# A change to a kernel

A Trainium2 kernel in raw Bass. Each change is traced through the code before it is run; then its result is given, and at the end why.

## The inputs

From the reference program:

~~~python
D_MODEL = 1024
BATCH = 1
SEQ = 256
DEPTH = 1
GLA_HEADS = 4
GLA_DK = D_MODEL // 16
GLA_DV = D_MODEL // 8
GLA_LOWRANK = 16
GLA_TAU = 16.0
GLA_CHUNK = 64
MOBA_HEADS = 4
MOBA_DH = 128
MOBA_BLOCK = 256
MOBA_TOPK = 3
MOBA_QCHUNK = 32
NUM_BUCKETS = 32
MAX_DISTANCE = 128
MAX_EXACT = NUM_BUCKETS // 2
D_FF = 2816
FFN_RES = 0.5
EPS = 1e-6
N_MOD = 9
GLA_QK_W = GLA_HEADS * GLA_DK
GLA_V_W = GLA_HEADS * GLA_DV
MOBA_W = MOBA_HEADS * MOBA_DH
IN_SIZES = (GLA_QK_W, GLA_QK_W, GLA_V_W, GLA_LOWRANK, GLA_V_W, MOBA_W, MOBA_W, MOBA_W, D_MODEL, D_MODEL)
IN_WIDTH = sum(IN_SIZES)
DEPTH_2 = 2
HEAD_DIM = 64
CONV_CH = 256
CONV_WIDTH = 3
HGRN_HEADS = 4
HGRN_DK = 64
HGRN_DV = 64
HGRN_QK = HGRN_HEADS * HGRN_DK
HGRN_WIDTH = HGRN_HEADS * HGRN_DV
CHUNK = 64
FOX_HEADS = 8
FOX_WIDTH = FOX_HEADS * HEAD_DIM
Q_BLOCK = 128
MIX_WIDTH = CONV_CH + HGRN_WIDTH + FOX_WIDTH
MIX_IN = sum(MIX_IN_SIZES)
MASK_VALUE = -1e30
_drawn_inputs = setup_inputs
def setup_inputs(seed=0):
    out = dict(first_inputs(seed))
    for name, value in second_inputs(seed + 1).items():
        if name != "x":
            out[name + "_2"] = value
    return out
def setup_inputs(seed=0):
    import zlib
    import numpy as np
    out = dict(_drawn_inputs(seed))
    spreads = {}
    factors = {'b_ada': 4.005,
     'norm_ff1': 4.383,
     'norm_mix': 2.799,
     'b_gla_lr': 5.848,
     'gla_norm': 6.442,
     'norm_ff2': 4.536,
     'ffn1_norm_2': 3.597,
     'hgrn_out_gain_2': 8.0,
     'fox_q_gain_2': 8.0,
     'fox_k_gain_2': 8.0,
     'ffn2_norm_2': 5.39}
    for name, (base, spread) in spreads.items():
        noise = np.random.default_rng([zlib.crc32(name.encode()), seed]).standard_normal(out[name].shape)
        drawn = base * np.exp(spread * noise) if base else spread * noise
        out[name] = __import__('jax').numpy.asarray(drawn.astype(out[name].dtype))
    for name, factor in factors.items():
        out[name] = (out[name] * factor).astype(out[name].dtype)
    return out
~~~

## The kernel

This version passes the check below. Parts that the changes do not touch are left out, as marked.

~~~python
from contextlib import ExitStack
import concourse.bass as bass
from concourse import mybir
import numpy as np
F32 = mybir.dt.float32
F32R = mybir.dt.float32r
U8 = mybir.dt.uint8
ALU = mybir.AluOpType
ACT = mybir.ActivationFunctionType
AX_X = mybir.AxisListType.X
P = 128
T = 256
TT = T // P
D = 1024
KD = D // P
F = 2816
KF = F // P
RING = 4
# ... lines 19 to 26 left out
EPS = 1e-6
# ... lines 28 to 42 stand in the diff
ATT_HEADS = [4, 8, 8]
ATT_DH = [128, 64, 64]
ATT_FIRST = [10, 7, 7]
LIN_DV = [128, 64, 64]
Q_AT, K_AT = 4, 6
LIN_AT = [0, 2, 2]
def chunk_columns():
# ... lines 50 to 61 left out
    for layer in (1, 2):
        ffn(2 * layer)
        add(f"in{layer}", [SLOT] * len(MIX_CHUNKS))
# ... lines 65 to 72 stand in the diff
    n = 0
    names = sorted(FIRST, key=FIRST.get)
    for name in names:
        UNIT[name] = n
# ... lines 77 to 81 left out
FOLLOWS = {"down1": "up2", "down2": "in1", "out1": "up3", "down3": "up4", "down4": "in2", "out2": "up5"}
SPLITS = ["up0", "in0", "branch", "out0", "up1", "up2", "in1", "out1", "up3", "up4", "in2", "out2", "up5"]
# ... lines 84 to 109 left out
def build(nc, a, out):
    with ExitStack() as ctx:
        ctx.enter_context(nc.allow_non_contiguous_dma(reason="two vectors of a few elements"))
        def sb(name, shape, dt=F32):
            return ctx.enter_context(nc.sbuf_tensor(name, shape, dt))
        def sem(name):
            return ctx.enter_context(nc.semaphore(name))
        raw = sb("raw", [P, RING, SLOT])
        early = ExitStack()
        ada_early = early.enter_context(nc.sbuf_tensor("ada_early", [P, KD, 2 * D], F32))
        early.close()
# ... lines 121 to 129 stand in the diff
        work = sb("work", [P, 4, T])
        silu, hid = work[:, 0:2], work[:, 2:4]
        gate_up = work[:].rearrange("p (a b) t -> p a b t", a=2)
        dec = work[:].rearrange("p (a b) t -> p a b t", a=2)
        f8 = work[0:8]
# ... lines 135 to 141 stand in the diff
        qz = in_turn[:].rearrange("p (a t) -> p a t", t=T)
        const = sb("const", [P, C_N])
        ones = sb("ones", [P, P])
        vec_a = sb("vec_a", [P, P])
# ... lines 146 to 150 left out
        eps = sb("eps", [P, 1])
# ... lines 152 to 166 left out
        st_max = sb("st_max", [P, 2, 8])
# ... lines 168 to 173 left out
        hidden = ExitStack()
        hhi = hidden.enter_context(nc.sbuf_tensor("hhi", [P, KF, T], F32R))
# ... lines 176 to 181 stand in the diff
        gat = sb("gat", [P, 20, T])
        lq, lk = gat[:, 16:18], gat[:, 18:20]
        mask_in = gat[:].rearrange("p a t -> p (a t)")[:, 0:(len(LEVELS) - 1) * P]
# ... lines 185 to 187 left out
        xqk = sb("xqk", [P, 2, 2, T])
        cross = sb("cross", [P, 4, P])
        prob = sb("prob", [P, 384])
        prob_t = sb("prob_t", [P, 384])
        psum = [ctx.enter_context(nc.psum_tensor(f"bank{i}", [P, 512], F32)) for i in range(4)]
        wide = ctx.enter_context(nc.psum_tensor("wide", [P, 1024], F32))
        ps_score = ctx.enter_context(nc.psum_tensor("ps_score", [P, 512], F32))
        ps_turn = ctx.enter_context(nc.psum_tensor("ps_turn", [P, 512], F32))
        acc = psum[0:2]
# ... lines 197 to 206 left out
        chunk_used = sem("chunk_used")
        evacuated = sem("evacuated")
# ... lines 209 to 235 left out
        uhi_ready = sem("uhi_ready")
        ulo_ready = sem("ulo_ready")
        mixed = sem("mixed")
        pe_glr, dve_glr, pe_z = sem("pe_glr"), sem("dve_glr"), sem("pe_z")
# ... lines 240 to 245 stand in the diff
        diffs, decays = sem("diffs"), sem("decays")
        xqk_ready, level_ready, level_taken = sem("xqk_ready"), sem("level_ready"), sem("level_taken")
        lin_ready, lin_taken = sem("lin_ready"), sem("lin_taken")
        lin_sq, lin_stat, lin_rms = sem("lin_sq"), sem("lin_stat"), sem("lin_rms")
        gate_sig = sem("gate_sig")
        f_ready, f_taken, f_log, negc_ready = sem("f_ready"), sem("f_taken"), sem("f_log"), sem("negc_ready")
        scores_ready, max_ready, exp_ready = sem("scores_ready"), sem("max_ready"), sem("exp_ready")
        prob_ready, prob_turned, prob_t_ready = sem("prob_ready"), sem("prob_turned"), sem("prob_t_ready")
        att_ready, att_taken = sem("att_ready"), sem("att_taken")
# ... lines 255 to 260 left out
        A_GLAN, A_BGL, A_HG, A_FQ, A_FK = 112, 113, 115, 117, 119
# ... lines 262 to 272 left out
        for at, name in ((A_HG, "hgrn_out_gain_2"), (A_FQ, "fox_q_gain_2"), (A_FK, "fox_k_gain_2")):
# ... lines 274 to 304 left out
        def next_gain(name):
            if name == "down1":
                return gain_f[:]
            return norm_gain(FOLLOWS[name])[0] if name in FOLLOWS else None
        def tiles_of(tile, m, it=0, per=0):
            if isinstance(it, int):
                return tile[:, m]
            return tile[:, bass.ds(it * per + m, 1)].rearrange("p a t -> p (a t)")
        def column(tile, m, it=0, per=0):
# ... lines 314 to 318 left out
        def kview(tile, slot, k, width):
            return tile[:, slot, 0:k * width].rearrange("p (k c) -> p k c", k=k)
        def score_bank(m, t):
            return ps_mod if m and t % 2 else ps_score
# ... lines 323 to 415 left out
        def _(pool):
# ... lines 417 to 474 left out
            def level_scale(m, l):
# ... lines 476 to 478 left out
                pool.wait_ge(decays, m * (len(LEVELS) - 1) + l + 1)
                if l >= 2:
                    pool.wait_ge(level_ready, m * len(LEVELS) + l - 1)
                nc.gpsimd.tensor_tensor(xl, halves(lk, s)[0], dl, ALU.mult)
# ... lines 483 to 489 stand in the diff
                    return vec_b[:, at:at + 1]
# ... lines 491 to 496 left out
                nc.gpsimd.tensor_tensor(y, y, b_, ALU.mult).then_inc(conv_ready, 1)
# ... lines 498 to 511 stand in the diff
                        level_diffs(m, l)
                if m:
                    conv(m)
            def affine(name, dst):
                g, b = norm_gain(name)
                i = STATS.index(name)
                for kk in range(4):
                    pool.wait_ge(scaled, 4 * i + kk + 1)
# ... lines 520 to 551 left out
        def _(act):
# ... lines 553 to 558 left out
            def split_ahead(n, it=0):
                if n + HI_LEAD < len(COLS):
                    split_hi(n + HI_LEAD, it)
            def split_u(name, ready, at):
                for kk in range(4):
                    act.wait_ge(ready, at + kk + 1)
                    nc.scalar.copy(uhi[:, 2 * kk:2 * kk + 2], u[:, 2 * kk:2 * kk + 2]).then_inc(uhi_ready, 2)
            def root_of_mean(name):
                i = STATS.index(name)
                act.wait_ge(stat, i + 1 + (i > 2))
                w = T if i < 3 else T + TT
                nc.scalar.activation(rstd[:, 0:w], ps_stat[:, 0:w], ACT.Sqrt, bias=eps[:], scale=1.0 / D).then_inc(rms, 1)
# ... lines 571 to 579 stand in the diff
                nc.scalar.activation(rstd_f, ps_stat[:, 0:T], ACT.Sqrt, bias=eps[:], scale=1.0 / D).then_inc(rms_f, 1)
                act.wait_ge(mean_f, 1)
                nc.scalar.activation(rstd[:, 0:T], sumsq_f, ACT.Sqrt, bias=eps[:], scale=1.0 / D).then_inc(rms_f, 1)
            def ffn(i):
                n0, e0 = seg(f"up{i}")
                def step(t, it=0):
                    dst = tiles_of(hhi, t, it, RING)
                    if i < 2:
                        act.wait_ge(chunk_used, it * RING + RING + n0 + t + 1)
                        nc.scalar.activation(silu[:, t % 2], acc[(e0 + t) % 2][:, 0:T], ACT.Silu).then_inc(silu_ready, 1)
# ... lines 590 to 592 left out
                    else:
# ... lines 594 to 598 left out
                        nc.scalar.copy(dst, pair[:, 1]).then_inc(hhi_ready, 1)
                up_turns(act, i, step)
                n0, e0 = seg(f"down{i}")
                g = next_gain(f"down{i}")
                def down(t, it=0):
                    split_ahead(n0 + t, it)
                    if t % 2 and g is not None:
                        gained_hi(g, e0 + t // 2, t // 2, it, 2, 2)
                with act.Fori(0, 2 * KD // RING - 1) as it:
                    for t in range(RING):
# ... lines 609 to 621 stand in the diff
                            act.wait_ge(evacuated, 2 + e0 + 1)
                        link(nc.scalar.activation(t_, z, ACT.Abs))
                        link(nc.scalar.activation(t_, t_, ACT.Exp, scale=-1.0))
                        if m:
                            link(nc.scalar.activation(gat[:, 12:14], z, ACT.Exp, scale=-1.0))
                        nc.scalar.activation(l_, t_, ACT.Ln, bias=1.0).then_inc(l_ready, 1)
                        if m:
                            for hp in range(2):
                                j = 2 * (m - 1) + hp
                                ins = nc.scalar.activation(gat[:, 14 + hp], gat[:, 12 + hp], ACT.Ln, bias=1.0,
                                                           scale=lb[:, j:j + 1])
                            ins.then_inc(l_ready, 1)
                            act.wait_ge(f_taken, m)
# ... lines 635 to 641 stand in the diff
                        c = 2 * (m - 1) + (s == K_AT + 1)
                        for half_, ps in enumerate((ps_turn, ps_score)):
                            act.wait_ge(qk_summed, 2 * c + half_ + 1)
                            link(nc.scalar.activation(qk_sq[:, 2 * half_:2 * half_ + 2],
# ... lines 646 to 698 stand in the diff
                          a["x"][0].rearrange("(a p) d -> p a d", p=P)).then_inc(x_in, 16)
# ... lines 700 to 702 left out
            nc.scalar.activation(c_act[:], vec_a[:, A_C:A_C + 8], ACT.Silu).then_inc(c_ready, 1)
            act.wait_ge(lb_in, 1)
            nc.scalar.activation(lbt[:, 4:8], lbt[:, 0:4], ACT.Exp).then_inc(lb_exp, 1)
# ... lines 706 to 731 left out
        def _(dve):
            link = Chain(dve, dve_done)
            def split_lo(n, it=0):
                cols = COLS[n]
                dve.wait_ge(hi_ready, it * RING + n + 1)
                nc.vector.tensor_tensor(wlo[:, n % RING, 0:cols], raw[:, n % RING, 0:cols],
                                        whi[:, n % RING, 0:cols].bitcast(F32), ALU.subtract).then_inc(lo_ready, 1)
            def split_ahead(n, it=0):
                if n + LO_LEAD < len(COLS):
                    split_lo(n + LO_LEAD, it)
            def split_u(name):
                q = SPLITS.index(name)
                for kk in range(4):
                    s = slice(2 * kk, 2 * kk + 2)
# ... lines 746 to 756 stand in the diff
                link(nc.vector.reciprocal(rstd[:, 0:T], rstd[:, 0:T]))
                for kk in range(4):
                    s = slice(2 * kk, 2 * kk + 2)
# ... lines 760 to 765 left out
            def scale_of(name):
                dve.wait_ge(rms, STATS.index(name) + 1)
# ... lines 768 to 899 left out
            def level_take(m, l):
                dve.wait_ge(level_ready, m * len(LEVELS) + l + 1)
                if m == 0 and l == 1:
                    dve.wait_ge(intra_clear, 1)
                if l == 0:
                    ins = nc.vector.tensor_copy(cross[:], wide[:].rearrange("p (a b c) -> p a b c", b=2, c=P)[:, :, 0])
                else:
                    ins = nc.vector.copy_predicated(intra[:], level_mask[:, l - 1].unsqueeze(1).to_broadcast([P, 8, P]),
                                                    wide[:].rearrange("p (a c) -> p a c", c=P))
                ins.then_inc(level_taken, 1)
            def softmax(m, t):
                c = sum(ATT_HEADS[:m]) + t
                st = st_max[:, t % 2]
                ps = score_bank(m, t)
                dve.wait_ge(scores_ready, c + 1)
                nc.vector.reduce_max(st[:, 0:1], ps[:, 0:P], AX_X)
                link(nc.vector.reduce_max(st[:, 1:2], ps[:, P:3 * P], AX_X))
                nc.vector.tensor_scalar(st[:, 2:4], st[:, 0:2], -1.0, None, ALU.mult).then_inc(max_ready, 1)
                dve.wait_ge(exp_ready, 2 * c + 2)
                link(nc.vector.reciprocal(st[:, 6:8], st[:, 4:6]))
                nc.vector.tensor_scalar(prob[:, 0:P], prob[:, 0:P], st[:, 6:7], None, ALU.mult)
                nc.vector.tensor_scalar(prob[:, P:3 * P], prob[:, P:3 * P], st[:, 7:8], None, ALU.mult
                                        ).then_inc(prob_ready, 1)
            def prob_take(m, t):
                c = sum(ATT_HEADS[:m]) + t
                dve.wait_ge(prob_turned, c + 1)
                nc.vector.tensor_copy(prob_t[:], ps_turn[:, 0:3 * P]).then_inc(prob_t_ready, 1)
            def att_take(m, t):
                c = sum(ATT_HEADS[:m]) + t
                dve.wait_ge(att_ready, c + 1)
                if m == 0:
                    ins = nc.vector.tensor_copy(u[:, 4 + t], ps_stat[:, T:2 * T])
                else:
                    q = slice(64 * (t % 2), 64 * (t % 2) + 64)
                    ins = nc.vector.tensor_copy(u[q, 4 + t // 2], ps_stat[q, T:2 * T])
                ins.then_inc(att_taken, 1)
# ... lines 936 to 952 left out
            def take(m, s):
# ... lines 954 to 974 left out
                elif kind == "f":
                    ins = v.tensor_tensor(dst, ps, by_token(2), ALU.mult)
                else:
# ... lines 978 to 994 stand in the diff
                                                ).then_inc(f_taken, 1)
                    if m == 0 and s == 1:
                        dve.wait_ge(pe_z, 1)
                        for hp in range(2):
# ... lines 999 to 1039 stand in the diff
                    for t in range(KD):
                        split_ahead(n0 + t)
                        ps = acc[(e0 + t) % 2]
                        dve.wait_ge(chunk_used, RING + n0 + t + 1)
                        nc.vector.tensor_tensor(u[:, t], ps[:, 0:T], gat[:, 4 + t], ALU.mult)
                        ins = nc.vector.tensor_tensor(silu[:, t % 2], ps[:, T:2 * T], gat[:, 12 + t], ALU.mult)
                        ins.then_inc(evacuated, 1)
                        dve.wait_ge(evacuated, 2 + e0 + t + 1)
                        ins = nc.vector.tensor_tensor(u[:, t], u[:, t], silu[:, t % 2], ALU.add)
                        if t % 2:
                            ins.then_inc(mixed, 1)
# ... lines 1051 to 1057 left out
                for t in range(4):
                    split_ahead(n0 + t)
                    dve.wait_ge(chunk_used, RING + n0 + t + 1)
# ... lines 1061 to 1069 left out
                                                      h[:, 2 * t:2 * t + 2], ALU.add)
# ... lines 1071 to 1078 stand in the diff
                nc.vector.memset(tile[:], value).then_inc(set_up, 1)
            dve.wait_ge(turned_a, 1)
            nc.vector.tensor_copy(vec_a[:, 0:A_ROWS], ps_score[:, 0:A_ROWS])
# ... lines 1082 to 1146 left out
            for c in range(TT * KD // 4):
                dve.wait_ge(out_turned, c + 1)
                nc.vector.tensor_copy(u[:].rearrange("p k t -> p (k t)")[:, c * 512:(c + 1) * 512],
                                      wide[:, c % 2 * 512:(c % 2 + 1) * 512]).then_inc(out_taken, 1)
        @block.tensor
        def _(pe):
            mm = nc.tensor.matmul
            def three(dst, wh, wl, xh, xl, first, last):
                mm(dst, wh, xh, start=first, stop=False)
                mm(dst, wh, xl, start=False, stop=False)
                return mm(dst, wl, xh, start=False, stop=last)
            def chunk_in(n, it=0):
# ... lines 1159 to 1177 stand in the diff
                        mm(d, uhi[:, k, c], vh[:, k], start=k == 0, stop=False)
                        mm(d, uhi[:, k, c], vl[:, k], start=False, stop=False)
                        ins = mm(d, ulo[:, k, c], vh[:, k], start=False, stop=k == KD - 1)
                return ins
# ... lines 1182 to 1201 left out
            def ffn(i):
                n0, e0 = seg(f"up{i}")
                waits = KD * SPLITS.index(f"up{i}")
                def step(t, it=0):
                    if i == 0 and t % KD == KD - 1:
# ... lines 1207 to 1214 stand in the diff
                with pe.Fori(0, 2 * KD // RING, wide_) as it:
                    for t in range(wide_ * RING):
                        if i == 0 and t == 1:
                            group_sum(2, it)
                        m, side = t // 2, t % 2
# ... lines 1220 to 1222 left out
                        if t < 2:
                            pe.wait_ge(hlo_ready, KF * i + KF // 2 * (side + 1))
# ... lines 1225 to 1267 left out
            def lin_norm(m):
                pe.wait_ge(lin_sq, m + 1)
                w = LIN_DV[m] * 4 // P
                xs = xqk[:].rearrange("p a b t -> p (a b t)")
                for j in range(w // 2):
                    ins = mm(wide[:, j * 512:(j + 1) * 512], ones[:] if m == 0 else same_head,
                             xs[:, j * 512:(j + 1) * 512], start=True, stop=True)
                ins.then_inc(lin_stat, 1)
# ... lines 1276 to 1295 left out
            def att_turn(m, t):
                c = sum(ATT_HEADS[:m]) + t
                pe.wait_ge(prob_ready, c + 1)
                if c:
                    pe.wait_ge(prob_t_ready, c)
                for j in range(3):
                    ins = nc.tensor.transpose(ps_turn[:, j * P:(j + 1) * P], prob[:, j * P:(j + 1) * P], ident)
                ins.then_inc(prob_turned, 1)
            def att_out(m, t):
                c = sum(ATT_HEADS[:m]) + t
                dh = ATT_DH[m]
                pe.wait_ge(prob_t_ready, c + 1)
                if c:
                    pe.wait_ge(att_taken, c)
                vals = [av[:, tt, t * dh:(t + 1) * dh] for tt in range(TT)]
                r = slice(0, P) if m == 0 else slice(64 * (t % 2), 64 * (t % 2) + 64)
                dst = ps_stat[r, T:2 * T]
# ... lines 1313 to 1318 stand in the diff
                    pe.wait_ge(qk_squared, 2 * c + half_ + 1)
                    mm(ps[:], same_head, qk_sq[:].rearrange("p k t -> p (k t)")[:, 512 * half_:512 * half_ + 512],
# ... lines 1321 to 1327 stand in the diff
                    for k in range(KD):
                        ins = mm(ps_stat[0:GLR_N, T:2 * T], wlr[:, k], u[:, k], start=k == 0, stop=k == KD - 1)
                    ins.then_inc(pe_glr, 1)
                else:
                    pe.wait_ge(wff_ready, 2)
# ... lines 1333 to 1371 stand in the diff
                    for t in range(KD):
                        chunk_in(n0 + t)
                        bank_free(e0 + t)
# ... lines 1375 to 1390 stand in the diff
            nc.tensor.transpose(ps_score[:, 0:A_ROWS], stage[0:A_ROWS, 0], const[0:A_ROWS, C_IDENT:C_IDENT + A_ROWS])
# ... lines 1392 to 1454 left out
~~~

## The check

Each version is built for the chip and then run in the instruction-level simulator with its race detector on. The run must end, and the outputs must be finite and agree with the reference within bounds. A version can fail by a data race, a semaphore race, a deadlock, NaN or inf, wrong values, a read of memory that it has not written, or a refusal by the build. The simulator fills memory that was never written with NaN and refuses most reads of bytes that still belong to an earlier tile.

## Change 1, to the kernel above

~~~diff
--- before.py
+++ after.py
@@ -28,15 +28,15 @@
 NEG = -1e30
 LEVELS = [128, 64, 32, 16, 8, 4, 2, 1, 0]
 MAX_EXACT, NUM_BUCKETS, MAX_DISTANCE = 16, 32, 128
-LIN_FIRST = 3
+LIN_FIRST = [3, 2, 2]
 TAU = 16.0
 GLA_CHUNKS = [("lq", 0, "f"), ("lk", 256, "f"), ("lv0", 512, "t"), ("lv1", 768, "t"),
               ("aq0", 1552, "f"), ("aq1", 1808, "f"), ("ak0", 2064, "f"), ("ak1", 2320, "f"),
               ("av0", 2576, "t"), ("av1", 2832, "t"), ("g0", 1040, "f"), ("g2", 1296, "f")] + \
              [(f"g{4 + 2 * i}", 3088 + 256 * i, "f") for i in range(8)]
 MIX_CHUNKS = [("g8", 1024, "f"), ("lq", 768, "f"), ("aq0", 1792, "f"), ("aq1", 2048, "f"),
-              ("ak0", 2304, "f"), ("ak1", 2560, "f"), ("lv0", 1280, "t"), ("av0", 2816, "t"), ("av1", 3072, "t"),
-              ("g4", 0, "f"), ("g6", 512, "f"), ("g12", 256, "f"), ("g0", 1536, "f")]
+              ("ak0", 2304, "f"), ("ak1", 2560, "f"), ("av0", 2816, "t"), ("g4", 0, "f"), ("av1", 3072, "t"),
+              ("g6", 512, "f"), ("g12", 256, "f"), ("lv0", 1280, "t"), ("g0", 1536, "f")]
 GLR_AT, GLR_N = 1024, 16
 FF_AT, FF_N = 3328, 8
 IN_CHUNKS = [GLA_CHUNKS, MIX_CHUNKS, MIX_CHUNKS]
@@ -65,8 +65,13 @@
         add(f"out{layer}", [SLOT] * 4)
         ffn(2 * layer + 1)
     return cols, first
-def mixer_steps(m):
-    return max(len(IN_CHUNKS[m]), LIN_FIRST + len(LEVELS) + 2, ATT_FIRST[m] + ATT_HEADS[m] + 3)
+def att_slot(m, s, side):
+    if m == 0:
+        return s - ATT_FIRST[m] if side else None
+    return 2 * (s - ATT_FIRST[m]) + side
+STEPS = [len(chunks) for chunks in IN_CHUNKS]
+LIN_OUT = [13, 12, 12]
+PAIRS = [[0, 1, 2, 3], [2, 3, 0, 1], [2, 3, 0, 1]]
 COLS, FIRST = chunk_columns()
 UNIT = {}
 def count_units():
@@ -121,9 +126,6 @@
         whi = sb("whi", [P, RING, SLOT], F32R)
         wlo = sb("wlo", [P, RING, SLOT], F32R)
         h = sb("h", [P, KD, T])
-        place_of_u = ExitStack()
-        uhi_2 = place_of_u.enter_context(nc.sbuf_tensor("uhi_2", [P, KD, T], F32R))
-        place_of_u.close()
         u = sb("u", [P, KD, T])
         uhi = sb("uhi", [P, KD, T], F32R)
         ulo = sb("ulo", [P, KD, T], F32R)
@@ -135,7 +137,7 @@
         glr = work[0:GLR_N, 2]
         toe_row = work[0:4, 0:2].rearrange("p a t -> p (a t)")[:, 0:384]
         place_of_in_turn = ExitStack()
-        ulo_2 = place_of_in_turn.enter_context(nc.sbuf_tensor("ulo_2", [P, KD, T], F32R))
+        mix_lo = place_of_in_turn.enter_context(nc.sbuf_tensor("mix_lo", [P, KD, T], F32R))
         place_of_in_turn.close()
         in_turn = sb("in_turn", [P, 2 * PIECE])
         ada_raw = in_turn[:].rearrange("p (a c) -> p a c", a=2)
@@ -176,6 +178,9 @@
         hlo = hidden.enter_context(nc.sbuf_tensor("hlo", [P, KF, T], F32R))
         hidden.close()
         lv = sb("lv", [P, TT, 512])
+        place_of_aq_ak = ExitStack()
+        mix_hi = place_of_aq_ak.enter_context(nc.sbuf_tensor("mix_hi", [P, KD, T], F32R))
+        place_of_aq_ak.close()
         aq = sb("aq", [P, 4, T])
         ak = sb("ak", [P, 4, T])
         av = sb("av", [P, TT, 512])
@@ -240,6 +245,7 @@
         z_ready = sem("z_ready")
         bcum_ready = sem("bcum_ready")
         conv_ready, qz_clear = sem("conv_ready"), sem("qz_clear")
+        lin_mixed = sem("lin_mixed")
         stat_f, rms_f, mean_f = sem("stat_f"), sem("rms_f"), sem("mean_f")
         l_ready = sem("l_ready")
         kexp_in, kexp_out = sem("kexp_in"), sem("kexp_out")
@@ -483,7 +489,7 @@
                 nc.gpsimd.tensor_tensor(xr, halves(lq, s)[1], dr, ALU.mult).then_inc(xqk_ready, 1)
             def conv(m):
                 x_, c_, b_, y, tmp = gat[:, 4:6], gat[:, 6:8], gat[:, 12:14], u[:, 0:2], gat[:, 10:12]
-                pool.wait_ge(evacuated, 2 + UNIT[f"in{m}"] + len(MIX_CHUNKS) - 1)
+                pool.wait_ge(evacuated, 2 + UNIT[f"in{m}"] + [name for name, _, _ in MIX_CHUNKS].index("g12") + 1)
                 link(nc.gpsimd.tensor_tensor(x_, x_, c_, ALU.mult))
                 def tap(w, hp):
                     at = B_CONV + 6 * (m - 1) + 2 * w + hp
@@ -498,14 +504,14 @@
             def mixer(m):
                 if m:
                     nc.gpsimd.memset(in_turn[:], 0.0).then_inc(qz_clear, 1)
-                for s in range(mixer_steps(m)):
+                for s in range(STEPS[m]):
                     if m == 0 and s == 2:
                         pool.wait_ge(mod_ready, 2 * (4 + 2))
                         nc.gpsimd.memset(intra[:], 0.0).then_inc(intra_clear, 1)
                     if m == 0 and s < KD - 1:
                         ada_load(5 * KD + 2 + 2 * s)
                         ada_load(5 * KD + 3 + 2 * s)
-                    l = s - LIN_FIRST
+                    l = s - LIN_FIRST[m]
                     if 1 <= l < len(LEVELS):
                         level_scale(m, l - 1)
                     if 0 <= l < len(LEVELS) - 1:
@@ -571,9 +577,9 @@
             def norm(name):
                 root_of_mean(name)
                 split_u(name, u_ready, 4 * STATS.index(name))
-            def gained_hi(g, e, k, it=0, per=0, per_e=0, dst=uhi):
+            def gained_hi(g, e, k, it=0, per=0, per_e=0):
                 act.wait_ge(evacuated, it * per_e + 2 + e + 1)
-                nc.scalar.activation(tiles_of(dst, k, it, per), tiles_of(h, k, it, per), ACT.Identity,
+                nc.scalar.activation(tiles_of(uhi, k, it, per), tiles_of(h, k, it, per), ACT.Identity,
                                      scale=column(g, k, it, per)).then_inc(uhi_ready, 1)
             def final_norms():
                 act.wait_ge(stat_f, 1)
@@ -609,13 +615,41 @@
                         down(t, it)
                 for t in range(2 * KD - RING, 2 * KD):
                     down(t)
+            def att_exp(m, t):
+                if t is None or not 0 <= t < ATT_HEADS[m]:
+                    return
+                c = sum(ATT_HEADS[:m]) + t + 1
+                act.wait_ge(max_ready, c)
+                if c > 1:
+                    act.wait_ge(prob_turned, c - 1)
+                for j, (lo, hi) in enumerate(((0, P), (P, 3 * P))):
+                    nc.scalar.activation(prob[:, lo:hi], score_bank(m, t)[:, lo:hi], ACT.Exp,
+                                         bias=st_max[:, t % 2, 2 + j:3 + j],
+                                         accum_out=st_max[:, t % 2, 4 + j:5 + j]).then_inc(exp_ready, 1)
+            def lin_root(m, xs, w):
+                act.wait_ge(lin_stat, m + 1)
+                link(nc.scalar.activation(xs, wide[:, 0:w * T].rearrange("p (k t) -> p k t", t=T), ACT.Ln, bias=eps[:],
+                                          scale=1.0 / LIN_DV[m]))
+                nc.scalar.activation(xs, xs, ACT.Exp, scale=-0.5).then_inc(lin_rms, 1)
+            def split_mixed_hi(m, pairs=range(4)):
+                for kk in pairs:
+                    if m and kk == 0:
+                        act.wait_ge(conv_ready, m)
+                    elif kk < 2:
+                        act.wait_ge(lin_mixed, m + 1)
+                    else:
+                        act.wait_ge(att_taken, sum(ATT_HEADS[:m + 1]))
+                    nc.scalar.copy(mix_hi[:, 2 * kk:2 * kk + 2], u[:, 2 * kk:2 * kk + 2]).then_inc(uhi_ready, 2)
             def mixer(m):
                 n0, e0 = seg(f"in{m}")
-                steps = len(IN_CHUNKS[m])
-                last = mixer_steps(m)
+                steps = STEPS[m]
                 z, t_, l_ = gat[:, 8:10], gat[:, 4:6], gat[:, 6:8]
-                for s in range(last):
-                    if s == 2:
+                w = LIN_DV[m] * 4 // P
+                lin = u[:, LIN_AT[m]:LIN_AT[m] + w]
+                xs = xqk[:].rearrange("p a b t -> p (a b) t")[:, 0:w]
+                ds = dec.rearrange("p a b t -> p (a b) t")[:, 0:w]
+                for s in range(steps):
+                    if s == LIN_FIRST[m] - 1:
                         if m == 0:
                             act.wait_ge(z_ready, 1)
                         else:
@@ -635,7 +669,7 @@
                             link(nc.scalar.activation(f8[:, 1], f8[:, 0], ACT.Abs))
                             link(nc.scalar.activation(f8[:, 1], f8[:, 1], ACT.Exp, scale=-1.0))
                             nc.scalar.activation(f8[:, 2], f8[:, 1], ACT.Ln, bias=1.0).then_inc(f_log, 1)
-                    if m and s == LIN_FIRST:
+                    if m and s == LIN_FIRST[m]:
                         act.wait_ge(kexp_in, m)
                         nc.scalar.activation(lk, t_, ACT.Exp, scale=-1.0).then_inc(kexp_out, 1)
                     if m and s in (Q_AT + 1, K_AT + 1):
@@ -646,53 +680,46 @@
                                                       ps[:].rearrange("p (a t) -> p a t", a=2), ACT.Ln, bias=eps[:],
                                                       scale=1.0 / ATT_DH[m]))
                         nc.scalar.activation(qk_sq[:], qk_sq[:], ACT.Exp, scale=-0.5).then_inc(qk_root, 1)
-                    l = s - LIN_FIRST
+                    l = s - LIN_FIRST[m]
                     if 0 <= l < len(LEVELS) - 1:
                         c = m * (len(LEVELS) - 1) + l + 1
                         act.wait_ge(diffs, c)
                         nc.scalar.activation(dec[:, l % 2], dec[:, l % 2], ACT.Exp,
                                              scale=1.0 / TAU if m == 0 else 1.0).then_inc(decays, 1)
-                    t = s - ATT_FIRST[m]
-                    if 0 <= t < ATT_HEADS[m]:
-                        c = sum(ATT_HEADS[:m]) + t + 1
-                        act.wait_ge(max_ready, c)
-                        act.wait_ge(prob_turned, c - 1) if c > 1 else None
-                        for j, (lo, hi) in enumerate(((0, P), (P, 3 * P))):
-                            ins = nc.scalar.activation(prob[:, lo:hi], score_bank(m, t)[:, lo:hi], ACT.Exp,
-                                                       bias=st_max[:, t % 2, 2 + j:3 + j],
-                                                       accum_out=st_max[:, t % 2, 4 + j:5 + j])
-                            ins.then_inc(exp_ready, 1)
+                    for side in range(2):
+                        att_exp(m, att_slot(m, s, side))
+                        if side == 0 and s == LIN_OUT[m] + (m == 0):
+                            act.wait_ge(lin_taken, m + 1)
+                            nc.scalar.activation(xs, lin, ACT.Square).then_inc(lin_sq, 1)
                     if s < steps:
                         split_ahead(n0 + s)
-                w = LIN_DV[m] * 4 // P
-                lin = u[:, LIN_AT[m]:LIN_AT[m] + w]
-                xs = xqk[:].rearrange("p a b t -> p (a b) t")[:, 0:w]
-                ds = dec.rearrange("p a b t -> p (a b) t")[:, 0:w]
-                act.wait_ge(lin_taken, m + 1)
-                nc.scalar.activation(xs, lin, ACT.Square).then_inc(lin_sq, 1)
-                act.wait_ge(lin_stat, m + 1)
-                link(nc.scalar.activation(xs, wide[:, 0:w * T].rearrange("p (k t) -> p k t", t=T), ACT.Ln, bias=eps[:],
-                                          scale=1.0 / LIN_DV[m]))
-                nc.scalar.activation(xs, xs, ACT.Exp, scale=-0.5).then_inc(lin_rms, 1)
-                nc.scalar.activation(ds, gat[:, 0:w], ACT.Sigmoid).then_inc(gate_sig, 1)
+                    if m == 0 and s == LIN_OUT[m] + 2:
+                        nc.scalar.activation(ds, gat[:, 0:w], ACT.Sigmoid).then_inc(gate_sig, 1)
+                        lin_root(m, xs, w)
+                    if m == 0 and s == STEPS[m] - 2:
+                        split_mixed_hi(m)
                 if m == 0:
+                    act.wait_ge(evacuated, 2 + e0 + steps)
                     nc.scalar.activation(gat[:, 4:20], gat[:, 4:20], ACT.Sigmoid).then_inc(gate_sig, 1)
-                if m:
-                    act.wait_ge(conv_ready, m)
-                split_u(f"y{m}", mixed, 4 * (m + (m > 0)))
+                else:
+                    split_mixed_hi(m, PAIRS[m][:2])
+                    act.wait_ge(evacuated, 2 + e0 + steps)
+                    nc.scalar.activation(ds, gat[:, 0:w], ACT.Sigmoid).then_inc(gate_sig, 1)
+                    split_mixed_hi(m, PAIRS[m][2:3])
+                    lin_root(m, xs, w)
+                    split_mixed_hi(m, PAIRS[m][3:])
                 if m == 0:
                     n0 = FIRST["branch"]
                     for t in range(KD):
                         split_ahead(n0 + t)
-                    act.wait_ge(chunk_used, RING + FIRST["out0"])
-                    split_u("merged", mixed, 4)
+                    split_u("merged", mixed, 0)
                 n0, e0 = seg(f"out{m}")
                 g = next_gain(f"out{m}")
                 for t in range(4):
                     split_ahead(n0 + t)
                     if g is not None:
                         for k in (2 * t, 2 * t + 1):
-                            gained_hi(g, e0 + t, k, dst=uhi_2)
+                            gained_hi(g, e0 + t, k)
             for dst, src in small_loads:
                 act.dma_start(dst, src).then_inc(small, 16)
             act.dma_start(u[:].rearrange("p k t -> p (k t)").rearrange("p (a d) -> p a d", a=TT),
@@ -746,11 +773,11 @@
                     dve.wait_ge(uhi_ready, KD * q + 2 * kk + 2)
                     nc.vector.tensor_tensor(ulo[:, s], u[:, s], uhi[:, s].bitcast(F32), ALU.subtract
                                             ).then_inc(ulo_ready, 2)
-            def gained_lo(q, g, k, it=0, per=0, hi=uhi, dst=ulo):
+            def gained_lo(q, g, k, it=0, per=0):
                 dve.wait_ge(uhi_ready, it * per + KD * q + k + 1)
-                nc.vector.scalar_tensor_tensor(out=tiles_of(dst, k, it, per), in0=tiles_of(h, k, it, per),
+                nc.vector.scalar_tensor_tensor(out=tiles_of(ulo, k, it, per), in0=tiles_of(h, k, it, per),
                                                scalar=column(g, k, it, per),
-                                               in1=tiles_of(hi, k, it, per).bitcast(F32),
+                                               in1=tiles_of(uhi, k, it, per).bitcast(F32),
                                                op0=ALU.mult, op1=ALU.subtract).then_inc(ulo_ready, 1)
             def scale_u(name):
                 dve.wait_ge(rms, STATS.index(name) + 1)
@@ -978,17 +1005,44 @@
                     for tt in range(TT):
                         ins = v.tensor_scalar(dst[:, tt], ps[:, tt], rstd[:, T + tt:T + tt + 1], None, ALU.mult)
                 ins.then_inc(evacuated, 1)
+            def att_phase(m, t):
+                if t is None:
+                    return
+                if 3 <= t < ATT_HEADS[m] + 3:
+                    att_take(m, t - 3)
+                if 2 <= t < ATT_HEADS[m] + 2:
+                    prob_take(m, t - 2)
+                if 0 <= t < ATT_HEADS[m]:
+                    softmax(m, t)
+            def lin_gate(m, lin, xs, ds):
+                at = A_GLAN if m == 0 else A_HG + m - 1
+                dve.wait_ge(gate_sig, [1, 3, 4][m])
+                link(nc.vector.tensor_tensor(ds, ds, gat[:, 0:LIN_DV[m] * 4 // P], ALU.mult))
+                dve.wait_ge(lin_rms, m + 1)
+                link(nc.vector.scalar_tensor_tensor(out=lin, in0=lin, scalar=vec_a[:, at:at + 1], in1=xs,
+                                                    op0=ALU.mult, op1=ALU.mult))
+                nc.vector.tensor_tensor(lin, lin, ds, ALU.mult).then_inc(lin_mixed, 1)
+            def split_mixed_lo(m, pairs):
+                q = SPLITS.index("branch" if m == 0 else f"out{m}")
+                for kk in pairs:
+                    c = slice(2 * kk, 2 * kk + 2)
+                    dve.wait_ge(uhi_ready, KD * q + 2 * PAIRS[m].index(kk) + 2)
+                    nc.vector.tensor_tensor(mix_lo[:, c], u[:, c], mix_hi[:, c].bitcast(F32), ALU.subtract
+                                            ).then_inc(ulo_ready, 2)
             def mixer(m):
                 n0, e0 = seg(f"in{m}")
-                steps = len(IN_CHUNKS[m])
-                for s in range(mixer_steps(m)):
+                w = LIN_DV[m] * 4 // P
+                lin = u[:, LIN_AT[m]:LIN_AT[m] + w]
+                xs = xqk[:].rearrange("p a b t -> p (a b) t")[:, 0:w]
+                ds = dec.rearrange("p a b t -> p (a b) t")[:, 0:w]
+                for s in range(STEPS[m]):
                     if m == 0 and s < KD:
                         ada_sum(5 * KD + 2 * s)
                         ada_sum(5 * KD + 2 * s + 1)
                     if m == 0 and s == 0:
                         dve.wait_ge(pe_glr, 1)
                         nc.vector.tensor_copy(glr, ps_stat[0:GLR_N, T:2 * T]).then_inc(dve_glr, 1)
-                    if m and s == 1:
+                    if m and s == 0:
                         dve.wait_ge(f_ready, m)
                         link(nc.vector.tensor_tensor(f8[:, 0], ps_score[0:8, 0:T], rstd[0:8, 0:T], ALU.mult))
                         nc.vector.tensor_scalar(f8[:, 0], f8[:, 0], fbias[:, m - 1:m], None, ALU.add
@@ -999,41 +1053,32 @@
                             ins = nc.vector.tensor_scalar(gat[:, 8 + hp], wide[:, hp * T:(hp + 1) * T],
                                                           vec_a[:, A_BGL + hp:A_BGL + hp + 1], None, ALU.add)
                         ins.then_inc(z_ready, 1)
-                    if s == LIN_FIRST:
+                    if s == LIN_FIRST[m]:
                         log_gates(m)
-                    l = s - LIN_FIRST
-                    if 2 <= l < len(LEVELS) + 2:
-                        level_take(m, l - 2)
                     if m and s in (Q_AT, K_AT):
                         dve.wait_ge(evacuated, 2 + e0 + s)
                         qk_square(m, aq if s == Q_AT else ak)
                     if m and s in (Q_AT + 1, K_AT + 1):
                         qk_norm(m, s == K_AT + 1)
-                    t = s - ATT_FIRST[m] - 1
-                    if 2 <= t < ATT_HEADS[m] + 2:
-                        att_take(m, t - 2)
-                    if 1 <= t < ATT_HEADS[m] + 1:
-                        prob_take(m, t - 1)
-                    t += 1
-                    if 0 <= t < ATT_HEADS[m]:
-                        softmax(m, t)
-                    if s < steps:
-                        split_ahead(n0 + s)
-                        take(m, s)
-                w = LIN_DV[m] * 4 // P
-                lin = u[:, LIN_AT[m]:LIN_AT[m] + w]
-                xs = xqk[:].rearrange("p a b t -> p (a b) t")[:, 0:w]
-                ds = dec.rearrange("p a b t -> p (a b) t")[:, 0:w]
-                dve.wait_ge(lin_ready, m + 1)
-                nc.vector.tensor_copy(lin, wide[:, 0:w * T].rearrange("p (k t) -> p k t", t=T)).then_inc(lin_taken, 1)
-                at = A_GLAN if m == 0 else A_HG + m - 1
-                dve.wait_ge(lin_rms, m + 1)
-                link(nc.vector.scalar_tensor_tensor(out=lin, in0=lin, scalar=vec_a[:, at:at + 1], in1=xs,
-                                                    op0=ALU.mult, op1=ALU.mult))
-                dve.wait_ge(gate_sig, [1, 3, 4][m])
-                link(nc.vector.tensor_tensor(ds, ds, gat[:, 0:w], ALU.mult))
-                nc.vector.tensor_tensor(lin, lin, ds, ALU.mult).then_inc(mixed, 4)
-                split_u("branch" if m == 0 else f"out{m}")
+                    for side in range(2):
+                        att_phase(m, att_slot(m, s, side))
+                        if side == 0 and s == LIN_OUT[m] + (m == 0):
+                            dve.wait_ge(lin_ready, m + 1)
+                            nc.vector.tensor_copy(lin, wide[:, 0:w * T].rearrange("p (k t) -> p k t", t=T)
+                                                  ).then_inc(lin_taken, 1)
+                    take(m, s)
+                    l = s - LIN_FIRST[m] - 1
+                    if 0 <= l < len(LEVELS):
+                        level_take(m, l)
+                    split_ahead(n0 + s)
+                    if m == 0 and s == LIN_OUT[m] + 2:
+                        lin_gate(m, lin, xs, ds)
+                    if m == 0 and s == STEPS[m] - 2:
+                        split_mixed_lo(m, range(4))
+                if m:
+                    split_mixed_lo(m, PAIRS[m][:3])
+                    lin_gate(m, lin, xs, ds)
+                    split_mixed_lo(m, PAIRS[m][3:])
                 if m == 0:
                     n0, e0 = seg("branch")
                     dve.wait_ge(gate_sig, 2)
@@ -1071,8 +1116,7 @@
                     ins.then_inc(evacuated, 1)
                     if m:
                         for k in (2 * t, 2 * t + 1):
-                            gained_lo(SPLITS.index(FOLLOWS[f"out{m}"]), next_gain(f"out{m}"), k,
-                                      hi=uhi_2, dst=ulo_2)
+                            gained_lo(SPLITS.index(FOLLOWS[f"out{m}"]), next_gain(f"out{m}"), k)
             dve.sem_inc(lo_ready, RING)
             dve.sem_inc(evacuated, 2)
             for tile, value in ((ones, 1.0), (eps, EPS), (zero8, 0.0), (half8, 0.5)):
@@ -1159,19 +1203,19 @@
                 pe.wait_ge(lo_ready, it * RING + RING + n + 1)
             def bank_free(e, it=0, per=1):
                 pe.wait_ge(evacuated, it * per + e + 1)
-            def feature_tiles(n, dst, tiles, width, kt, waits=None, x=(uhi, ulo)):
+            def feature_tiles(n, dst, tiles, width, kt, waits=None):
                 vh, vl = kview(whi, n % RING, KD, width), kview(wlo, n % RING, KD, width)
-                for j in range(tiles):
+                for j in tiles:
                     c = slice(j * P, (j + 1) * P)
                     for k in range(kt):
                         if waits is not None and j == 0 and k % 2 == 0:
                             pe.wait_ge(ulo_ready, waits + k + 2)
-                        ins = three(dst[:, j * T:(j + 1) * T], vh[:, k, c], vl[:, k, c], x[0][:, k], x[1][:, k],
+                        ins = three(dst[:, j * T:(j + 1) * T], vh[:, k, c], vl[:, k, c], uhi[:, k], ulo[:, k],
                                     k == 0, k == kt - 1)
                 return ins
-            def token_tiles(n, dst):
+            def token_tiles(n, dst, tiles):
                 vh, vl = kview(whi, n % RING, KD, 256), kview(wlo, n % RING, KD, 256)
-                for tt in range(TT):
+                for tt in tiles:
                     c = slice(tt * P, (tt + 1) * P)
                     for k in range(KD):
                         d = dst[:, tt * 256:(tt + 1) * 256]
@@ -1207,8 +1251,8 @@
                         group_sum(t // KD, it)
                     chunk_in(n0 + t, it)
                     bank_free(e0 + t, it, RING)
-                    feature_tiles(n0 + t, acc[(e0 + t) % 2], 2, 2 * P, KD, waits if t == 0 else None,
-                                  (uhi_2, ulo_2) if i in (3, 5) else (uhi, ulo)).then_inc(chunk_used, 1)
+                    feature_tiles(n0 + t, acc[(e0 + t) % 2], range(2), 2 * P, KD, waits if t == 0 else None
+                                  ).then_inc(chunk_used, 1)
                 up_turns(pe, i, step)
                 n0, e0 = seg(f"down{i}")
                 wide_ = 2 if i == 0 else 1
@@ -1313,6 +1357,15 @@
                 mm(dst[:, 0:P], vals[0], prob_t[:, 0:P], start=True, stop=True)
                 mm(dst[:, P:T], vals[0], prob_t[:, P:2 * P], start=True, stop=False)
                 mm(dst[:, P:T], vals[1], prob_t[:, 2 * P:3 * P], start=False, stop=True).then_inc(att_ready, 1)
+            def att_phase(m, t):
+                if t is None:
+                    return
+                if 0 <= t < ATT_HEADS[m]:
+                    att_scores(m, t)
+                if 1 <= t < ATT_HEADS[m] + 1:
+                    att_turn(m, t - 1)
+                if 2 <= t < ATT_HEADS[m] + 2:
+                    att_out(m, t - 2)
             def qk_stat(m, j):
                 c = 2 * (m - 1) + j
                 for half_, ps in enumerate((ps_turn, ps_score)):
@@ -1321,7 +1374,6 @@
                        start=True, stop=True).then_inc(qk_summed, 1)
             def mixer(m):
                 n0, e0 = seg(f"in{m}")
-                steps = len(IN_CHUNKS[m])
                 waits = KD * SPLITS.index(f"in{m}")
                 pe.wait_ge(ulo_ready, waits + KD)
                 if m == 0:
@@ -1333,39 +1385,37 @@
                     for k in range(KD):
                         ins = mm(ps_score[0:FF_N, 0:T], wff[:, m - 1, k], h[:, k], start=k == 0, stop=k == KD - 1)
                     ins.then_inc(f_ready, 1)
-                for s in range(mixer_steps(m)):
+                for s in range(STEPS[m]):
                     if m == 0 and s in (0, 4, 8):
                         group_sum(4 + s // 4)
-                    if s < steps:
-                        n = n0 + s
-                        chunk_in(n)
-                        bank_free(e0 + s)
-                        dst = acc[(e0 + s) % 2]
+                    chunk_in(n0 + s)
+                    bank_free(e0 + s)
+                    dst = acc[(e0 + s) % 2]
+                    for side in range(2):
                         if IN_CHUNKS[m][s][2] == "t":
-                            ins = token_tiles(n, dst)
+                            ins = token_tiles(n0 + s, dst, [side])
                         else:
-                            ins = feature_tiles(n, dst, 2, 256, KD)
-                        ins.then_inc(chunk_used, 1)
+                            ins = feature_tiles(n0 + s, dst, [side], 256, KD)
+                        if side:
+                            ins.then_inc(chunk_used, 1)
+                        att_phase(m, att_slot(m, s, side))
+                        if m and side == 0 and s == LIN_OUT[m]:
+                            lin_out(m)
                     if m == 0 and s == 0:
                         pe.wait_ge(dve_glr, 1)
                         for hp in range(2):
                             ins = mm(wide[:, hp * T:(hp + 1) * T], wgl[:, hp * P:(hp + 1) * P], glr,
                                      start=True, stop=True)
                         ins.then_inc(pe_z, 1)
-                    l = s - LIN_FIRST - 1
+                    if m and s in (Q_AT, K_AT):
+                        qk_stat(m, s == K_AT)
+                    l = s - LIN_FIRST[m] - 1
                     if 0 <= l < len(LEVELS):
                         level_scores(m, l)
-                    if m and s in (Q_AT, K_AT):
-                        qk_stat(m, s == K_AT)
-                    t = s - ATT_FIRST[m]
-                    if 0 <= t < ATT_HEADS[m]:
-                        att_scores(m, t)
-                    if 1 <= t < ATT_HEADS[m] + 1:
-                        att_turn(m, t - 1)
-                    if 2 <= t < ATT_HEADS[m] + 2:
-                        att_out(m, t - 2)
-                lin_out(m)
-                lin_norm(m)
+                    if m == 0 and s == LIN_OUT[m]:
+                        lin_out(m)
+                    if s == LIN_OUT[m] + (m == 0):
+                        lin_norm(m)
                 if m == 0:
                     n0, e0 = seg("branch")
                     pe.wait_ge(ulo_ready, KD * SPLITS.index("branch") + KD)
@@ -1375,16 +1425,35 @@
                         vh, vl = kview(whi, (n0 + t) % RING, KD, P), kview(wlo, (n0 + t) % RING, KD, P)
                         for j in range(2):
                             for k in range(4 * j, 4 * j + 4):
-                                ins = three(acc[(e0 + t) % 2][:, j * T:(j + 1) * T], vh[:, k], vl[:, k], uhi[:, k],
-                                            ulo[:, k], k % 4 == 0, k % 4 == 3)
+                                ins = three(acc[(e0 + t) % 2][:, j * T:(j + 1) * T], vh[:, k], vl[:, k], mix_hi[:, k],
+                                            mix_lo[:, k], k % 4 == 0, k % 4 == 3)
                         ins.then_inc(chunk_used, 1)
                 n0, e0 = seg(f"out{m}")
                 waits = KD * SPLITS.index(f"out{m}")
-                for t in range(4):
-                    chunk_in(n0 + t)
-                    bank_free(e0 + t)
-                    feature_tiles(n0 + t, acc[(e0 + t) % 2], 2, 256, KD, waits if t == 0 else None
-                                  ).then_inc(chunk_used, 1)
+                if m == 0:
+                    for t in range(4):
+                        chunk_in(n0 + t)
+                        bank_free(e0 + t)
+                        feature_tiles(n0 + t, acc[(e0 + t) % 2], range(2), 256, KD, waits if t == 0 else None
+                                      ).then_inc(chunk_used, 1)
+                    return
+                order = [k for kk in PAIRS[m] for k in (2 * kk, 2 * kk + 1)]
+                for ts, tiles in (((0, 1), order[:6]), ((0, 1), order[6:]), ((2,), order), ((3,), order)):
+                    for t in ts:
+                        if order[0] in tiles:
+                            chunk_in(n0 + t)
+                            bank_free(e0 + t)
+                        vh, vl = kview(whi, (n0 + t) % RING, KD, 256), kview(wlo, (n0 + t) % RING, KD, 256)
+                        for j in range(2):
+                            c = slice(j * P, (j + 1) * P)
+                            for k in tiles:
+                                if t == 0 and j == 0:
+                                    pe.wait_ge(ulo_ready, waits + 2 * (order.index(k) // 2) + 2)
+                                ins = three(acc[(e0 + t) % 2][:, j * T:(j + 1) * T], vh[:, k, c], vl[:, k, c],
+                                            mix_hi[:, k], mix_lo[:, k], j == 0 and k == order[0],
+                                            j == 1 and k == order[-1])
+                        if order[-1] in tiles:
+                            ins.then_inc(chunk_used, 1)
             pe.sem_inc(chunk_used, RING)
             pe.wait_ge(consts, 16)
             pe.wait_ge(small, 16 * len(small_loads))
~~~

### Trace

1. The hunks, in order.
 - `LIN_FIRST` becomes [3,2,2]. `MIX_CHUNKS` is reordered: av0 at 6, g4 7, av1 8, g6 9, g12 10, lv0 11, g0 12.
 - `att_slot`, `STEPS`, `LIN_OUT` and `PAIRS` replace `mixer_steps`.
 - `uhi_2` (over u) goes. `mix_lo` takes the place of `ulo_2` over `in_turn`; `mix_hi` lies over `aq` and `ak`. Semaphore `lin_mixed` is new.
 - Pool: the conv wait and the step counts.
 - ACT: `gained_hi` writes uhi; `att_exp`, `lin_root` and `split_mixed_hi` are new.
 - DVE: `gained_lo` writes ulo; attention in half-steps; `take` now precedes `level_take`; `lin_gate` and `split_mixed_lo` are new; the f gate moves from s=1 to s=0.
 - PE: tile lists, half-step attention, `lin_out` moved inside the loop, branch, out1 and out2 matmuls from mix_hi/mix_lo, t=0 and t=1 of out1/out2 in two k passes.

2. Trip counts. For m=0, t = s-10 on side 1, with 20 steps, so t reaches 9; `att_take` needs t up to 4+2=6. For m=1, t = 2(s-7)+side with 13 steps reaches 11; `att_take(7)` needs t=10, which is s=12 side 0. Levels: l = s-4 gives l=8 at s=12 (m=0), and l = s-3 gives l=8 at s=11. Nothing is dropped at the ends.

3. Can the half-step phases deadlock? At phase t, PE issues `att_scores(t)`, `att_turn(t-1)`, `att_out(t-2)`. The turn waits `prob_ready` of t-1 (DVE phase t-1) and `prob_t_ready` for t-2, which DVE gives in phase t before `softmax(t)`. `att_out(t-2)` waits `att_taken` for t-3, first in DVE phase t. ACT's exp of t waits `prob_turned` for t-1, which needs nothing later. In m=1, t=3 (s=8 side 1), all these precede DVE `take(8)`, and PE's `bank_free(e0+8)` needs only take(6). No cycle.

4. Value and key chunks. av0 (heads 0 to 3) is taken at s=6 and first read by `att_out(0)` at t=2, s=8. av1 is taken at s=8 and read by `att_out(4)` at t=6, s=10. `softmax` at later DVE places carries `prob_ready` to PE, after these takes. ak1 at s=5 precedes `qk_square` at s=6 and `qk_norm` at s=7.

5. lv0 now arrives at s=11 and `lin_out` runs on PE at s=12 side 0. Is lv written? `bank_free(e0+12)` covers only take(10). The body of `lin_out` is left out. On DVE, though, `take(m, s)` now precedes `level_take(m, l)`, and level 8 at s=11 follows take(11). A consumer of the finished intra matrix, and of the reused `wide`, needs level 8's `level_taken`; VectorE's queue is strict FIFO by the Trainium skill's PSUM page. The printed lines place the producer suitably; the wait itself is unseen.

6. Linear branch, m=1: DVE s=12 runs `att_take(7)`, then waits `lin_ready`. PE gives it after side 0 and phase 10. ACT squares after `lin_taken`; PE `lin_norm` waits `lin_sq` after side 1; none waits on DVE take(12). ACT then splits pairs 2, 3, waits 2+e0+13, sets `gate_sig`, splits 0, runs `lin_root`, and waits `lin_mixed` for pair 1. DVE does lo 2, 3, 0, then `lin_gate`, then lo 1. No cycle. m=0: `lin_out` at s=13, take and norm at 14, root and gate at 15, splits at 18. The gate wait values 1, 3, 4 fit the increments.

7. Does `mix_hi` overwrite live q or k? For m=1 pairs 2 and 3 go first, after `att_taken` 12, hence after every `att_scores`. For m=0, pairs 0 and 1 wait only `lin_mixed` 1 and land on aq. DVE's `lin_gate` at s=15 follows phase 5, where `prob_take(3)` waited `prob_turned` 4, itself after `att_scores(3)` on PE. Closed by that chain.

8. Does `mix_lo` hit live `in_turn`? In m=0 the ada pieces end with `ada_sum` at s=7, against s=18. In m=1 the zero-padded q is last read by head 7, before `att_take(7)`. The next Pool memset of `in_turn` shows no wait in `mixer`. Before m=2 the old version read `ulo_2` as late as up3, so the left-out Pool code had to order a later point than out1. Before m=1 Pool needs a point after the branch matmuls; `affine` waits `scaled`, but its call order is left out. This stays a residual doubt.

9. Semaphore counts. `uhi_ready` rises by 2 in the order 2, 3, 0, 1, and DVE waits `KD * q + 2 * PAIRS[m].index(kk) + 2`: matched. PE waits `ulo_ready` at `waits + 2 * (order.index(k) // 2) + 2`: 2, 4, 6, then 8. `mixed` is now raised only by the merge, four times, and read from 0. uhi is free for "merged", since the branch reads mix_hi and `mixed` follows in0 on PE.

10. Two k passes in out1. Bank t=0: j=0, k=4 has start=True and clears the whole bank's bits. j=1 has start=False, so its first write meets clear bits and overwrites. A start at j=1 would have wiped j=0's open group. The second pass (k=2, 3) adds with bits set. t=1 uses the other acc bank. `chunk_used` rises only after the second pass, in order 0, 1, 2, 3. PE needs chunk n0+1 before releasing n0: DVE's `split_ahead(n0)` precedes its wait on chunk n0, so a lead of one suffices.

11. Scratch in gat. The take of g4 moves to s=7; ACT reads t_ = gat[:,4:6] for lk at s=2, and DVE's `level_take` at s=4 to 6 waits on results made from lk. g6 and g12 keep their place against levels: old g12 at 11 followed `level_take(6)`, new g12 at 10 follows `level_take(6)` at s=9. Conv waits 2+e0+11, matching g12 at 10, and g4 and g6 are earlier.

12. The f gate at s=0 reads `rstd` before take(0). `f_ready` comes before PE's loop. ACT's `f_taken` wait moves to s=1 and `log_gates` to s=2, the same spacing. Where `rstd` is inverted for m=1 is left out, so a preparation inside `take` would break it; nothing printed shows one.

13. `gained_hi` into uhi during out1: PE reads mix_hi there, and in1's reads of uhi precede it on PE, with `evacuated` waited. up3 and up5 read uhi and ulo as written. mix_hi also lies in the hidden-layer region, but hhi is written only after up3's matmuls, behind out1.

14. Forecast: no fault is met in the printed lines. The riskiest new access is `mix_hi` over aq/ak in m=0, closed by `prob_take(3)`'s wait ahead of `lin_gate`. Doubt remains over `lin_out`'s wait for lv, Pool's order before the memset, and `rstd` at s=0. A pass is the likelier outcome; a data race is the chief alternative.

Verdict before the run: it passes the check (chance of passing: 75 in 100).

### Result

The version passed the check.

## Why change 1 passed

A near version failed with a data race:

~~~text
RaceCondition: Single-core race (core 0)
READ(gat) without proper synchronization with prior op WRITE(gat) which is DVE instruction #311, but this READ is only synchronized with DVE instructions through #308.
Prior Instruction I-4413 : DVE TensorScalarPtr wait:S[chunk_used]>=61 out=[dt.float32@gat_set+4096:[[5120, 128], [1, 512]]] in=[dt.float32@bank0_set:[[512, 128], [1, 512]], 1] op0=AluOpType.mult reverse0=False op1=AluOpType.bypass reverse1=False apply_transpose=False is_tensor_scalar_addr=False is_scalar_tensor_tensor=False is_tensor_tensor_scan=False negate_second_output=False  update:S[evacuated]++1
[cut]
~~~

From that version to this one:

~~~diff
--- before.py
+++ after.py
@@ -700,4 +700,5 @@
                         split_mixed_hi(m)
                 if m == 0:
+                    act.wait_ge(evacuated, 2 + e0 + steps)
                     nc.scalar.activation(gat[:, 4:20], gat[:, 4:20], ACT.Sigmoid).then_inc(gate_sig, 1)
                 else:
@@ -1450,5 +1451,6 @@
                                     pe.wait_ge(ulo_ready, waits + 2 * (order.index(k) // 2) + 2)
                                 ins = three(acc[(e0 + t) % 2][:, j * T:(j + 1) * T], vh[:, k, c], vl[:, k, c],
-                                            mix_hi[:, k], mix_lo[:, k], k == order[0], k == order[-1])
+                                            mix_hi[:, k], mix_lo[:, k], j == 0 and k == order[0],
+                                            j == 1 and k == order[-1])
                         if order[-1] in tiles:
                             ins.then_inc(chunk_used, 1)
~~~

The easiest place to break was the end of ACT's `mixer` for m=0, where `nc.scalar.activation(gat[:, 4:20], gat[:, 4:20], ACT.Sigmoid)` reads every branch gate. The old code waited `lin_taken` after the loop, and DVE raised it only after all its takes. That ordered the Sigmoid behind them. The change moves `lin_taken` to s=14, ahead of `take(m, s)` in that step, so it no longer covers takes 14 to 19. The new line `act.wait_ge(evacuated, 2 + e0 + steps)` does, since `steps` is 20.

The near version lacks that line. Its message names a DVE write waiting `S[chunk_used]>=61`; 4 + n + 1 = 61 gives n=56. Layer 0's `in0` starts at 22 + 16 = 38, so this is s=18, `g16`. The offset 4096 in rows of 5120 = 20 * 256 is element 16 * 256: `gat[:, 16:18]`, which agrees. The reader is not named, but the only wait that the repair adds stands directly before this Sigmoid, and the other hunk changes only PE's accumulation flags. The read was ordered only through DVE #308, the write being #311; the waits of `split_mixed_hi` at s=18 for `lin_mixed` and `att_taken`, both raised before take(18), do not cover it. The deciding rule comes from the message and the code: where no drain or barrier stands between, a read on another engine is ordered behind the write by a wait, direct or through a chain, for an increment on the write itself or on a later compute instruction of the writing engine; waits for earlier increments do not cover it.

On a chip. No chip run of this version is shown, and a pass in the simulator leaves that open.

The trace in hindsight. The deciding place was missed: step 6 walks m=0 as "root and gate at 15, splits at 18" and never reaches the Sigmoid over `gat[:, 4:20]` or its wait at 2 + e0 + 20. Steps 3, 7 and 9 close real risks of the change: the half-step phases, `mix_hi` over live q and k, and the count order of `uhi_ready`. Step 5 rested on the left-out `lin_out`, step 8 on left-out Pool code, and step 12 on left-out `rstd` preparation. The simulator pass settles those three doubts for the simulator only.

To carry over. When a step is moved earlier in a software-pipelined kernel, list every later reader that relied on that step's semaphore as an implied wait for all earlier work, and check that each still has a wait that covers its own producer's last write.
